# A change to a kernel

A Trainium2 kernel in Tile. Each change is traced through the code before it is run; then its result is given, and at the end why.

## The inputs

From the reference program:

~~~python
D_MODEL = 1024
BATCH = 1
SEQ = 1024
DEPTH = 2
CHUNK = 64
Q_BLOCK = 128
N_EVEN = (DEPTH + 1) // 2
N_ODD = DEPTH // 2
MLA_HEADS = 8
MLA_Q_LORA = 384
MLA_KV_LORA = 256
MLA_NOPE = 64
MLA_ROPE = 32
MLA_V = 64
SB_HEADS = 8
SB_HEAD_DIM = 64
SB_W = SB_HEADS * SB_HEAD_DIM
AB_WIDTH = MLA_HEADS * MLA_V + SB_W
AB_IN = MLA_Q_LORA + MLA_KV_LORA + MLA_ROPE + 3 * SB_W + AB_WIDTH
DIFF_HEADS = 8
DIFF_HEAD_DIM = 64
DIFF_QK = DIFF_HEADS * 2 * DIFF_HEAD_DIM
DIFF_WIDTH = DIFF_HEADS * 2 * DIFF_HEAD_DIM
DIFF_IN = 2 * DIFF_QK + 2 * DIFF_WIDTH
REL_BUCKETS = 32
REL_MAX_DIST = 128
ROPE_THETA = 10000.0
NORM_EPS = 1e-6
SUBLN_EPS = 1e-5
NEG_INF = -1e30
kernel_name = 'hybrid_mla_stickbreak_diffattn_encoder'
_drawn_inputs = setup_inputs
def setup_inputs(seed: int = 0) -> dict:
    key = jax.random.key(seed)
    ks = jax.random.split(key, 24)
    nrm = lambda k, shape, s: jax.random.normal(k, shape, jnp.float32) * s
    D = D_MODEL
    return {
        'x': nrm(ks[0], (BATCH, SEQ, D), 1.0),
        'c': nrm(ks[1], (BATCH, D), 1.0),
        'pos_offset': (jax.random.randint(ks[2], (BATCH,), 0, 64) * CHUNK).astype(jnp.int32),
        'rel_bias_table': nrm(ks[3], (REL_BUCKETS, DIFF_HEADS), 0.5),
        'ada_w': nrm(ks[4], (DEPTH, D, 3 * D), D ** -0.5),
        'ada_b': nrm(ks[5], (DEPTH, 3 * D), 0.01),
        'norm_g': 1.0 + nrm(ks[6], (DEPTH, D), 0.01),
        'final_g': 1.0 + nrm(ks[7], (D,), 0.01),
        'ab_w_in': nrm(ks[8], (N_EVEN, D, AB_IN), D ** -0.5),
        'ab_q_norm_g': 1.0 + nrm(ks[9], (N_EVEN, MLA_Q_LORA), 0.01),
        'ab_kv_norm_g': 1.0 + nrm(ks[10], (N_EVEN, MLA_KV_LORA), 0.01),
        'ab_w_uq': nrm(ks[11], (N_EVEN, MLA_Q_LORA, MLA_HEADS * (MLA_NOPE + MLA_ROPE)), MLA_Q_LORA ** -0.5),
        'ab_w_ukv': nrm(ks[12], (N_EVEN, MLA_KV_LORA, MLA_HEADS * (MLA_NOPE + MLA_V)), MLA_KV_LORA ** -0.5),
        'ab_w_out': nrm(ks[13], (N_EVEN, AB_WIDTH, D), AB_WIDTH ** -0.5),
        'dif_w_in': nrm(ks[14], (N_ODD, D, DIFF_IN), D ** -0.5),
        'dif_lam_q1': nrm(ks[15], (N_ODD, DIFF_HEAD_DIM), 0.1),
        'dif_lam_k1': nrm(ks[16], (N_ODD, DIFF_HEAD_DIM), 0.1),
        'dif_lam_q2': nrm(ks[17], (N_ODD, DIFF_HEAD_DIM), 0.1),
        'dif_lam_k2': nrm(ks[18], (N_ODD, DIFF_HEAD_DIM), 0.1),
        'dif_subln_g': 1.0 + nrm(ks[19], (N_ODD, 2 * DIFF_HEAD_DIM), 0.01),
        'dif_w_out': nrm(ks[20], (N_ODD, DIFF_WIDTH, D), DIFF_WIDTH ** -0.5),
    }
def setup_inputs(seed=0):
    import zlib
    import numpy as np
    out = dict(_drawn_inputs(seed))
    spreads = {}
    factors = {'ada_b': 4.59,
     'norm_g': 8.0,
     'final_g': 34.347,
     'ab_q_norm_g': 8.0,
     'ab_kv_norm_g': 8.0,
     'dif_lam_q1': 4.693,
     'dif_lam_k1': 6.304,
     'dif_lam_q2': 4.985,
     'dif_lam_k2': 8.0,
     'dif_subln_g': 64.0,
     'rel_bias_table': 3.043}
    for name, (base, spread) in spreads.items():
        noise = np.random.default_rng([zlib.crc32(name.encode()), seed]).standard_normal(out[name].shape)
        drawn = base * np.exp(spread * noise) if base else spread * noise
        out[name] = __import__('jax').numpy.asarray(drawn.astype(out[name].dtype))
    for name, factor in factors.items():
        out[name] = (out[name] * factor).astype(out[name].dtype)
    return out
~~~

## The kernel

This version passes the check below. Parts that the changes do not touch are left out, as marked.

~~~python
import math
from contextlib import ExitStack
import numpy as np
import concourse.bass as bass
import concourse.tile as tile
from concourse import mybir
from concourse.masks import make_identity
from concourse._compat import with_exitstack
F32 = mybir.dt.float32
F32R = mybir.dt.float32r
BF16 = mybir.dt.bfloat16
I32 = mybir.dt.int32
AF = mybir.ActivationFunctionType
ALU = mybir.AluOpType
AX = mybir.AxisListType
PSUM = bass.MemoryType.PSUM
DRAM = bass.MemoryType.DRAM
P = 128
D = 1024
S = 1024
KC = D // P
NT = S // P
NB_AB = 22
NEG = -1e30
ORDER = (4, 0, 5, 1, 6, 2, 7, 3)
ORDER_SEQ = (0, 1, 4, 2, 3, 5, 6, 7)
LAM_INIT = 0.8 - 0.6 * math.exp(-0.3)
NREL = 1152
NZB = 4
VB0 = 2
EH = "pool"
EL = "pool"
N_FILL = (3, 3, 2, 3, 2, 3, 4, 4)
QB1 = 3
N_AHEAD = ((0, "vs", 1), (1, "zt", 2), (2, "w_st", 2), (3, "w_st", 2))
SC = "aava"
WLO = ("vec", "vec", "vec", "pool", "pool")
PT1 = 3
MFT = (2, 3)
ZB1 = 2
INV_FREQ = (
# ... lines 42 to 46 left out
BUCKET_STARTS = (
# ... lines 48 to 52 left out
def _two_pi_parts():
    rest = 2.0 * math.pi
    parts = []
    for _ in range(3):
        m, e = math.frexp(rest)
        part = math.ldexp(math.floor(m * 1024.0) / 1024.0, e)
        parts.append(part)
        rest -= part
    parts.append(rest)
    return parts
@with_exitstack
def kernel_body(ctx, tc, a, out):
    nc = tc.nc
    mm = nc.tensor.matmul
    def dma(dst, src):
        dst = dst.bitcast(F32) if dst.dtype == F32R else dst
        src = src.bitcast(F32) if src.dtype == F32R else src
        return nc.sync.dma_start(dst, src)
    const = ctx.enter_context(tc.tile_pool(name="const", bufs=1))
    wpool = ctx.enter_context(tc.tile_pool(name="wpool", bufs=2))
    rpool = ctx.enter_context(tc.tile_pool(name="rpool", bufs=16))
    dram = ctx.enter_context(tc.tile_pool(name="dram", bufs=1, space=DRAM))
    ps_s = ctx.enter_context(tc.tile_pool(name="ps_s", bufs=3, space=PSUM))
    ps_t = ctx.enter_context(tc.tile_pool(name="ps_t", bufs=2, space=PSUM))
    ps_v = ctx.enter_context(tc.tile_pool(name="ps_v", bufs=1, space=PSUM))
    ps_d = ctx.enter_context(tc.tile_pool(name="ps_d", bufs=2, space=PSUM))
    def res(name, dt=F32R):
        return rpool.tile([P, S], dt, name=name, tag="res")
    def s_bank():
        return ps_s.tile([P, 512], F32, name="sc", tag="sc")
    def t_bank():
        return ps_t.tile([P, 512], F32, name="tr", tag="tr")
    def v_bank():
        return ps_v.tile([P, 512], F32, name="pv", tag="pv")
    def d_bank():
        return ps_d.tile([P, 512], F32, name="psd", tag="psd")
    zs_d = dram.tile([4, P, S], F32, name="zs_d")
    yh_d = [dram.tile([8, P, S], F32, name=f"yh{i}_d") for i in range(2)]
    yl_d = [dram.tile([8, P, S], F32, name=f"yl{i}_d") for i in range(2)]
    cqh_d = dram.tile([3, P, S], F32, name="cqh_d")
    cql_d = dram.tile([3, P, S], F32, name="cql_d")
    ckh_d = dram.tile([2, P, S], F32, name="ckh_d")
    ckl_d = dram.tile([2, P, S], F32, name="ckl_d")
    tq_d = dram.tile([2, P, S], F32, name="tq_d")
    rq_d = dram.tile([NT, P], F32, name="rq_d")
    rkv_d = dram.tile([NT, P], F32, name="rkv_d")
    krot_d = dram.tile([P, S], F32, name="krot_d")
    xp_d = dram.tile([S, D], F32, name="xp_d")
    x1_d = dram.tile([S, D], F32, name="x1_d")
    rel_r = dram.tile([8, NREL], F32, name="rel_r")
    rel_d = dram.tile([8, 24, NREL], F32, name="rel_d")
    rin_d = dram.tile([8, NT, P], F32, name="rin_d")
    rst_d = dram.tile([8, NT, P], F32, name="rst_d")
    gate_d = dram.tile([2, D], F32, name="gate_d")
    smalls = const.tile([P, 82], F32, name="smalls")
# ... lines 108 to 110 left out
    identf = const.tile([P, P], F32, name="identf")
    make_identity(nc, identf)
    identb = const.tile([P, P], BF16, name="identb")
    make_identity(nc, identb)
    ones_sq = const.tile([P, P], F32, name="ones_sq")
    nc.gpsimd.memset(ones_sq, 1.0)
    ones = ones_sq[:, 0:1]
    mask_sb = const.tile([P, P], BF16, name="mask_sb")
# ... lines 119 to 121 left out
    mask_ch = const.tile([P, P], BF16, name="mask_ch")
    nc.gpsimd.memset(mask_ch, 0.0)
    nc.gpsimd.memset(mask_ch[0:64, 64:128], NEG)
    modc = [const.tile([P, 16], F32, name=f"modc{i}") for i in range(2)]
    gsc = [const.tile([P, 8], F32, name=f"gsc{i}") for i in range(2)]
    c_act = const.tile([P, 8], F32, name="c_act")
    neglam = const.tile([P, 1], F32, name="neglam")
    subgl = const.tile([P, 1], F32, name="subgl")
    def sub(eng, out_, x_, y_):
        return (nc.vector if eng == "vec" else nc.gpsimd).tensor_tensor(out_, x_, y_, op=ALU.subtract)
    def split(hi, lo, src, eng_hi="act", eng_lo="vec"):
        if eng_hi == "act":
            nc.scalar.copy(hi, src)
        else:
            (nc.vector if eng_hi == "vec" else nc.gpsimd).tensor_copy(hi, src)
        return sub(eng_lo, lo, src, hi.bitcast(F32))
    def wprep(src, n=1024, eng_hi="act", eng_lo="pool", alloc=None):
        st = wpool.tile([P, 1024], F32, name="w_st", tag="w_st")
        dma(st[:, :n], src)
        alloc = alloc or (lambda name: wpool.tile([P, 1024], F32R, name=name, tag=name))
        hi, lo = alloc("w_hi"), alloc("w_lo")
        split(hi[:, :n], lo[:, :n], st[:, :n], eng_hi, eng_lo)
        return hi[:, :n], lo[:, :n]
    def mm3(ps, sh, sl, mh, ml, start, stop):
        mm(ps, sh, mh, start=start, stop=False)
        mm(ps, sh, ml, start=False, stop=False)
        mm(ps, sl, mh, start=False, stop=stop)
    def dense_fm(w, rhs, evac, bank=None):
        wh, wl = (t.rearrange("p (k c) -> p k c", c=P) for t in w)
        nk = len(rhs)
        for half in range(2):
            ps = (bank or d_bank)()
            sl = slice(half * 512, half * 512 + 512)
            for k in range(nk):
                mm3(ps, wh[:, k, :], wl[:, k, :], rhs[k][0][:, sl], rhs[k][1][:, sl], k == 0, k == nk - 1)
            evac(ps, half, sl)
    def rstd_cols(pool, ss, n, scale, eps, name, extra=None, bufs=2):
        h, r, t = (pool.tile([P, n], F32, name=name + x, tag=name + x, bufs=bufs) for x in "hrt")
        if extra is None:
            nc.vector.tensor_scalar(h, ss, scale, eps, op0=ALU.mult, op1=ALU.add)
        else:
            nc.vector.scalar_tensor_tensor(t, extra, eps, extra, op0=ALU.mult, op1=ALU.mult)
            nc.vector.scalar_tensor_tensor(h, ss, scale, t, op0=ALU.mult, op1=ALU.add)
        ri = r.bitcast(I32)
        nc.vector.tensor_scalar(ri, h.bitcast(I32), 1, None, op0=ALU.logical_shift_right)
        nc.vector.tensor_scalar(ri, ri, -1, 0x5F3759DF, op0=ALU.mult, op1=ALU.add)
        nc.vector.tensor_scalar(h, h, -0.5, None, op0=ALU.mult)
        for _ in range(3):
            nc.vector.tensor_mul(t, r, r)
            nc.vector.tensor_mul(t, t, h)
            nc.vector.scalar_tensor_tensor(r, t, 1.5, r, op0=ALU.add, op1=ALU.mult)
        return r
    def row_out(pool, cols, n, dst, bank):
        tr = bank()
        nc.tensor.transpose(tr[0:n, 0:P], cols, identf)
        row = pool.tile([16, P], F32, name="row", tag="row", bufs=2)
        nc.vector.tensor_copy(row[0:n], tr[0:n, 0:P])
        dma(dst, row[0:n])
    def row_bc(src, n):
        o = src.rearrange("(o t) p -> o (t p)", o=1)
        if src.shape[0] == NT:
            return o.to_broadcast([n, S])
        return o.rearrange("o (b x) -> o b x", b=2).to_broadcast([n, 2, 256])
    def cols_bc(dg, cols, bank):
        ps = bank()
        for n in range(4):
            sl = slice(n * P, n * P + P)
            nc.vector.tensor_scalar(dg[:, sl], identf, cols[:, n:n + 1], None, op0=ALU.mult)
            mm(ps[:, sl], ones_sq, dg[:, sl], start=True, stop=True)
        return ps
    def row_sums(tile_of, nt, bank):
        ps = bank()
        for t in range(nt):
            mm(ps[:, t:t + 1], tile_of(t), ones, start=True, stop=True)
        return ps[:, 0:nt]
    def modulate(pool, hT, layer, k, sl, src, eng_hi, eng_lo, tag="hf", bufs=3):
        hf = pool.tile([P, 512], F32, name="hf", tag=tag, bufs=bufs)
        nc.scalar.activation(hf, src, AF.Identity, scale=gsc[layer][:, k:k + 1], bias=modc[layer][:, k:k + 1])
        return split(hT[k][0][:, sl], hT[k][1][:, sl], hf, eng_hi, eng_lo)
    def mod_finish(layer):
        nc.vector.tensor_scalar(gsc[layer], modc[layer][:, 8:16], 1.0, None, op0=ALU.add)
        nc.vector.tensor_mul(gsc[layer], gsc[layer], ng[:, layer * 8:layer * 8 + 8])
    def z_evac(z, func, scale):
        def evac(ps, half, sl):
            nc.scalar.activation(z[:, sl], ps, func, scale=scale)
            if func == AF.Sigmoid:
                nc.vector.tensor_mul(z[:, sl], z[:, sl], ps)
            else:
                nc.vector.scalar_tensor_tensor(z[:, sl], z[:, sl], 1.0, ps, op0=ALU.add, op1=ALU.mult)
        return evac
    def v_evac(vs, scale=None):
        def evac(ps, half, sl):
            if scale is None:
                nc.scalar.copy(vs[:, sl], ps)
            else:
                nc.vector.tensor_mul(vs[:, sl], ps, scale[:, sl])
        return evac
    def v_rows(vs, hi, lo, n):
        for g in range(2):
            tr = t_bank()
            for j in range(4):
                nc.tensor.transpose(tr[:, j * P:(j + 1) * P], vs[:, (4 * g + j) * P:(4 * g + j + 1) * P], identf)
            src = tr.rearrange("p (t e d) -> p t e d", t=4, e=n)
            nc.scalar.copy(hi(g), src)
            sub("vec", lo(g), src, hi(g).bitcast(F32))
    def v_pair(vs, vt):
        v_rows(vs, lambda g: vt[:, 4 * g:4 * g + 4, 0::3, :], lambda g: vt[:, 4 * g:4 * g + 4, 1:3, :], 2)
    def pieces(i):
        L = P * (i + 1)
        if i < 4:
            return [(0, L, max(256, L))]
        return [(0, 512, 512), (512, L - 512, max(256, L - 512))]
    def scores(i, pairs, mask):
        q = slice(i * P, i * P + P)
        got = []
        for lo_, n, nn in pieces(i):
            ps = s_bank()
            diag = mask is not None and lo_ <= i * P < lo_ + n
            for m, (st, mv) in enumerate(pairs):
                mm(ps[:, :nn], st[:, q], mv[:, lo_:lo_ + nn], start=m == 0, stop=not diag and m == len(pairs) - 1)
            if diag:
                mm(ps[:, i * P - lo_:i * P - lo_ + P], identb, mask, start=False, stop=True)
            got.append((ps[:, :n], slice(lo_, lo_ + n)))
        return got
    def transpose_chunk(c, pa, pb):
        tiles = []
        for j in range(c + 1):
            tr = t_bank()
            lo_ = 0 if j < c else P
            if j < c:
# ... lines 252 to 255 left out
            th = pools["pt"].tile([P, 512], F32R, name="pt_h", tag="pt_h")
            tl = pools["pt"].tile([P, 512], F32R, name="pt_l", tag="pt_l")
# ... lines 258 to 263 left out
    def pv_chunk(dst, tiles, passes):
        n = len(tiles)
        for j, tt in enumerate(tiles):
            for m in range(2):
                kb = 2 * j + 1 - m
                ps_ = passes(kb)
                for x, (st, w) in enumerate(ps_):
                    mm(dst, st, tt[w][:, m * 256:m * 256 + 256],
                       start=j == 0 and m == 0 and x == 0,
                       stop=j == n - 1 and m == 1 and x == len(ps_) - 1)
    def run_heads(weights_fn, passes, done, mid=None, seq=False):
        pt = {}
        pv = None
        order, mids, turns = (ORDER_SEQ, (4, 7), (2, 5, 6, 7)) if seq else (ORDER, (3, 7), (2, 3, 6, 7))
        for idx, i in enumerate(order):
# ... lines 279 to 281 left out
            if idx in turns:
# ... lines 283 to 285 left out
                if n % 2 == 0:
                    pv = v_bank()
                tiles = transpose_chunk(c, pt[2 * c], pt[2 * c + 1])
                pv_chunk(pv[:, b * 256:b * 256 + 256], tiles, passes)
                if n % 2 == 1:
                    done(pv, n // 2)
    def w_tile(i):
        if i < 4:
            return pools["pw"].tile([P, 512], F32, name="f0", tag="f0", bufs=2)
        return pools["pw"].tile([P, 1024], F32, name="g0", tag="g0", bufs=3)
    def u_tile(i):
        if i < 4:
            return pools["pu"].tile([P, 514], F32, name="f1", tag="f1", bufs=2)
        return pools["pu"].tile([P, 1026], F32, name="g1", tag="g1", bufs=2)
    def qk_dense(w, hT, b_t, bank=None):
        a_t = pools["qk"].tile([P, S], F32R, name="qk_a", tag="qk_a")
        k_t = pools["qk"].tile([P, S], F32R, name="qk_k", tag="qk_k")
        def evac(ps, half, sl):
            split(a_t[:, sl], k_t[:, sl], ps, "act", "vec")
        dense_fm(w, hT, evac, bank)
        dma(b_t[0:64], k_t[0:64])
        dma(k_t[0:64], a_t[64:128])
        dma(a_t[64:128], a_t[0:64])
        return a_t, b_t, k_t
    def zero_lo(n, pool):
        ts = [pool.tile([P, S], F32R, name=f"qk_b{j}", tag=f"qk_b{j}", bufs=1) for j in range(n)]
        for t_ in ts:
            nc.gpsimd.memset(t_[64:128].bitcast(F32), 0.0)
        return ts
    def half_passes(vt, e):
        st = lambda kb: vt[:, kb, 2 * e:2 * e + 2, :].rearrange("p s d -> p (s d)")
        return lambda kb: [(st(kb), 0), (st(kb), 1)]
    def par_view(ap, par, seq=False):
        if seq:
            return halves(ap[:, 512 * par:512 * par + 512])
        return ap.rearrange("p (b c x) -> p c b x", b=2, c=2)[:, par]
    def halves(ap):
        return ap.rearrange("p (b x) -> p b x", b=2)
    def col(i, seq=False):
        return i if seq else (i // 2) % 2 * 4 + i // 4 * 2 + i % 2
    def put_y(layer, blk, par, y, keep, pool, tag_h, tag_l, bufs):
        if keep is not None:
            split(halves(keep[par][0]), halves(keep[par][1]), y, "act", "vec")
            return
        yh = pool.tile([P, 512], F32R, name="yh", tag=tag_h, bufs=bufs)
        yl = pool.tile([P, 512], F32R, name="yl", tag=tag_l, bufs=bufs)
        split(halves(yh), halves(yl), y, "act", "pool")
        dma(par_view(yh_d[layer][blk], par), halves(yh))
        dma(par_view(yl_d[layer][blk], par), halves(yl))
    def keep_y():
        return [(pools["qk"].tile([P, S], F32R, name="y_h", tag="qk_a")[:, :512],
                 pools["qk"].tile([P, S], F32R, name="y_l", tag="qk_k")[:, :512]) for _ in range(2)]
    def finish_half(pool, pv, par, e, ot, seq=False):
        mine = slice(0, 64) if e == 0 else slice(64, 128)
        other = slice(64, 128) if e == 0 else slice(0, 64)
        cp = pool.tile([P, 512], F32, name="cp", tag="cp", bufs=1)
        nc.scalar.copy(cp[mine], pv[other])
        nc.vector.tensor_tensor(par_view(ot, par, seq)[mine], halves(pv)[mine], halves(cp)[mine], op=ALU.add)
    def load_wo(layer, half, f2s, alloc, gate, eng):
        wo = {}
        for f2 in f2s:
            st = wpool.tile([P, 1024], F32, name="w_st", tag="w_st")
# ... lines 348 to 357 left out
    def load_y(layer, t, f0, n, pool=None):
        yt = []
        for src, nm in ((yh_d[layer], "hi"), (yl_d[layer], "lo")):
            if pool is None:
                y_ = wpool.tile([P, 1024], F32R, name="w_" + nm, tag="w_" + nm)
            else:
                y_ = pool.tile([P, 4 * P], F32R, name="y_" + nm, tag="y_" + nm, bufs=2)
            y_ = y_.rearrange("p (f c) -> p f c", c=P)[:, :n, :]
            dma(y_, src[f0:f0 + n, :, t * P:t * P + P].rearrange("f p c -> p f c"))
            yt.append(y_)
        return {f0 + j: (yt[0][:, j, :], yt[1][:, j, :]) for j in range(n)}
    def rows_of(y2, t, f, seq=False):
        o = col(t, seq) % 4 * P
        return {f: tuple(y_[:, o:o + P] for y_ in y2[col(t, seq) // 4])}
    def cycle_bank():
        cyc[0] += 1
        return (s_bank, s_bank, s_bank, d_bank, d_bank)[cyc[0] % 5]()
    def out_half(ys, wo, fs, x_, xr, bank):
        ps = bank()
        for n, f in enumerate(fs):
            mm3(ps, ys[f][0], ys[f][1], wo[f][0], wo[f][1], n == 0, n == len(fs) - 1)
        nc.vector.tensor_tensor(x_, ps, xr, op=ALU.add)
    def load_gate(pool, layer, half, tag="gate", bufs=1):
        g = pool.tile([P, 512], F32, name="gate", tag=tag, bufs=bufs)
        dma(g, gate_d[layer:layer + 1, half * 512:half * 512 + 512].to_broadcast([P, 512]))
        return g
    pools = {}
    cyc = [0]
    FIN_BANK = (t_bank, s_bank)
    NLD = 6
    hT = [(res(f"h0h{k}"), res(f"h0l{k}")) for k in range(KC)]
    with tc.tile_pool(name="a0", bufs=1, reuse_waits="tile") as a0:
        sgc = a0.tile([P, 8], F32, name="sgc")
        nc.scalar.activation(sgc, c_sb, AF.Sigmoid)
        nc.vector.tensor_mul(c_act, c_sb, sgc)
        cb = a0.tile([P, D], F32, name="cb", tag="cs")
        dma(cb, a["c"].to_broadcast([P, D]))
        csg = a0.tile([P, D], F32, name="csg", tag="junkd")
        nc.scalar.activation(csg, cb, AF.Sigmoid)
        nc.vector.tensor_mul(cb, cb, csg)
        ada_st = {}
        def ada_load(k):
            ada_st[k] = a0.tile([P, 2, D], F32, name="ada_st", tag="ld", bufs=NLD)
            return dma(ada_st[k].rearrange("p i d -> p (i d)"), a["ada_t"][k - 1] if k else a["ada_0"])
        def wide(name, tag):
            return a0.tile([P, S], F32, name=name, tag=tag, bufs=4)
        def x_load(g):
            ts = []
            for t in range(4 * g, 4 * g + 4):
                xt = wide("xt", "ab"[g])
                dma(xt, a["x"][t * P:t * P + P, :])
                ts.append(xt)
            return ts
        def x_norm(xts):
            ss = a0.tile([P, 4], F32, name="ss", tag="ss", bufs=2)
            for j, xt in enumerate(xts):
                junk = a0.tile([P, D], F32, name="junk", tag="junk")
                nc.scalar.activation(junk, xt, AF.Square, accum_out=ss[:, j:j + 1])
            rs = rstd_cols(a0, ss, 4, 1.0 / D, 1e-6, "rc")
            for j, xt in enumerate(xts):
                if SC[j] == "a":
                    nc.scalar.activation(xt, xt, AF.Copy, scale=rs[:, j:j + 1])
                else:
                    last = nc.vector.tensor_scalar(xt, xt, rs[:, j:j + 1], None, op0=ALU.mult)
            return last
        def dots(st):
            m = a0.tile([P, 2], F32, name="adm", tag="adm", bufs=4)
            for n in range(2):
                junk = a0.tile([P, D], F32, name="junkd", tag="junkd")
                nc.vector.tensor_tensor_reduce(junk, st[:, n, :], cb, op0=ALU.mult, op1=ALU.add, scale=1.0, scalar=0.0,
                                               accum_out=m[:, n:n + 1])
            return m
        def ada_block(k):
            m = dots(ada_st[k]) if k else a0_ps
            nc.vector.tensor_tensor(modc[0][:, k::8], m, adab[:, k:16:8], op=ALU.add)
            return nc.vector.scalar_tensor_tensor(gsc[0][:, k:k + 1], modc[0][:, 8 + k:9 + k], 1.0, ng[:, k:k + 1],
                                                  op0=ALU.add, op1=ALU.mult)
        def x_mod(g, k, xts, lo):
            tr = t_bank()
            for j in range(4):
                nc.tensor.transpose(tr[:, j * P:(j + 1) * P], xts[j][:, k * P:(k + 1) * P], identf)
            hf = a0.tile([P, 512], F32, name="hf", tag="hf", bufs=3)
            sl = slice(g * 512, g * 512 + 512)
            nc.scalar.activation(hf, tr, AF.Identity, scale=gsc[0][:, k:k + 1], bias=modc[0][:, k:k + 1])
            hi = nc.scalar.copy(hT[k][0][:, sl], hf)
            return sub(lo, hT[k][1][:, sl], hf, hT[k][0][:, sl].bitcast(F32)), hi
        in_a0 = lambda tag, bufs: (lambda t_: (lambda name: t_[:, 0 if name == "w_hi" else 1, :]))(
            a0.tile([P, 2, 1024], F32R, name="wl", tag=tag, bufs=bufs))
        wl = []
        def w_load(b):
            alloc = (lambda name: wpool.tile([P, 1024], F32R, name=name, tag=name)) if b < 2 else \
                in_a0("acc", 1) if b == 2 else in_a0("ld", NLD)
            hi, lo = alloc("w_hi"), alloc("w_lo")
            st = wpool.tile([P, 1024], F32, name="w_st", tag="w_st") if b < 2 else wide("wst", "b")
            dma(st, a["w0"][16 + b])
            split(hi, lo, st, "act", WLO[b])
            wl.append(tuple(t_.rearrange("p (k c) -> p k c", c=P) for t_ in (hi, lo)))
        x0 = x_load(0)
        ada_load(0)
        a0_ps = v_bank()[:, 0:2]
        st0 = ada_st[0].rearrange("p i d -> p (i d)").rearrange("p (k i c) -> p k i c", i=2, c=P)
        for n in range(2):
            for k in range(KC):
                mm(a0_ps[:, n:n + 1], st0[:, k, n, :], c_act[:, k:k + 1], start=k == 0, stop=k == KC - 1)
        normed = x_norm(x0)
        with tc.issue_after(normed.ins):
            known = ada_block(0)
            x_mod(0, 0, x0, "vec")
            with tc.issue_after(known.ins):
                for b in (0, 1):
                    w_load(b)
# ... lines 469 to 473 left out
        loaded = ada_load(3)
        with tc.issue_after(loaded.ins):
            x1 = x_load(1)
        fb = [s_bank(), s_bank(), s_bank(), d_bank(), d_bank()]
        for k in range(KC):
            if k + 1 < KC:
                known = ada_block(k + 1)
                _, done = x_mod(0, k + 1, x0, "vec")
                if k + 4 < KC:
                    held = ada_load(k + 4)
            if k == 2:
                with tc.issue_after(known.ins), tc.issue_after(done.ins):
                    x_norm(x1)
            for b in range(5):
                mm3(fb[b], wl[b][0][:, k, :], wl[b][1][:, k, :], hT[k][0][:, :512], hT[k][1][:, :512], k == 0, k == KC - 1)
        sqt = {}
        def latent_evac(b, half, ps):
            sl = slice(half * 512, half * 512 + 512)
            if b % 2 == 0:
                sqt[half, b // 2] = wide("lsq", "ab"[half])
            gain, hi_d, lo_d, j = (qg, cqh_d, cql_d, b) if b < 3 else (kvg, ckh_d, ckl_d, b - 3)
            nc.scalar.activation(sqt[half, b // 2][:, b % 2 * 512:b % 2 * 512 + 512], ps, AF.Square)
            lh = a0.tile([P, 512], F32R, name="lat_h", tag="lat_h", bufs=2)
            ll = a0.tile([P, 512], F32R, name="lat_l", tag="lat_l", bufs=2)
            nc.scalar.activation(lh, ps, AF.Copy, scale=gain[:, j:j + 1])
            nc.vector.scalar_tensor_tensor(ll, ps, gain[:, j:j + 1], lh.bitcast(F32), op0=ALU.mult, op1=ALU.subtract)
            dma(hi_d[j][:, sl], lh)
            return dma(lo_d[j][:, sl], ll)
        for k in range(KC):
            ready, _ = x_mod(1, k, x1, "vec")
        for b in range(5):
            latent_evac(b, 0, fb[b])
        for b in range(5):
            ps = (s_bank, d_bank)[b % 2]()
            for k in range(KC):
                mm3(ps, wl[b][0][:, k, :], wl[b][1][:, k, :], hT[k][0][:, 512:], hT[k][1][:, 512:], k == 0, k == KC - 1)
            latent_evac(b, 1, ps)
        with tc.issue_after(ready.ins):
            pos_i = a0.tile([P, 1], I32, name="pos_i")
            dma(pos_i, a["pos"].to_broadcast([P, 1]))
            pos_f = a0.tile([P, 1], F32, name="pos_f")
            nc.vector.tensor_copy(pos_f, pos_i)
            ar = a0.tile([P, S], F32, name="ar", tag="ld", bufs=NLD)
            dma(ar, a["arange"].to_broadcast([P, S]))
            cs = a0.tile([P, S], F32, name="cs", tag="cs")
            nred = a0.tile([P, S], F32, name="nred", tag="junkd")
# ... lines 520 to 526 left out
            nc.vector.tensor_scalar(ar, ar, -3.1415925, None, op0=ALU.max)
            nc.scalar.activation(cs, ar, AF.Sin, scale=cst[:, 3:4])
            lamt = a0.tile([P, 4, 64], F32, name="lamt", tag="ld", bufs=NLD)
            dma(lamt.rearrange("p n d -> p (n d)"), a["lam"].to_broadcast([P, 256]))
            lj = a0.tile([P, 2, 64], F32, name="lj")
            nc.vector.tensor_mul(lj, lamt[:, 0::2, :], lamt[:, 1::2, :])
            le = a0.tile([P, 2], F32, name="le")
# ... lines 534 to 538 left out
        tab = a0.tile([32, 8], F32, name="tab")
        dma(tab, a["tab"])
        rows = a0.tile([8, NREL], F32, name="rows", tag="junk")
        for s3 in range(3):
            cl = slice(s3 * 384, s3 * 384 + 384)
            oh = a0.tile([32, 512], F32, name="oh", tag="hf", bufs=3)
            dma(oh[:, :384], a["onehot"][:, cl])
            ps = t_bank()
            mm(ps[0:8, :384], tab, oh[:, :384], start=True, stop=True)
            nc.scalar.mul(rows[:, cl], ps[0:8, :384], 8.0)
        dma(rel_r, rows)
        gt = a0.tile([P, 16], F32, name="gt")
        def ada_rest():
            bias = adab.rearrange("p (i n) -> p i n", n=8)
            for n in range(2):
                dst, b_ = ((gt, bias[:, 2::3, :]), (modc[1], bias[:, 3:5, :]))[n]
                dst = dst.rearrange("p (i n) -> p i n", n=8)
                for k in range(KC):
                    st = a0.tile([P, 2, D], F32, name="ada_st", tag="ld", bufs=NLD)
                    dma(st.rearrange("p i d -> p (i d)"), a["ada_r"][n, k])
                    nc.vector.tensor_tensor(dst[:, :, k], dots(st), b_[:, :, k], op=ALU.add)
                    yield k
        rest = ada_rest()
        def more(n):
            with tc.issue_after(ready.ins):
                for _ in range(n):
                    next(rest, None)
        def latent_norm(b0, n, row_d):
            part = lambda half, b: sqt[half, b // 2][:, b % 2 * 512:b % 2 * 512 + 512]
            for half in range(2):
                for b in range(b0 + 1, b0 + n):
                    nc.gpsimd.tensor_tensor(part(half, b0), part(half, b0), part(half, b), op=ALU.add)
            ss = row_sums(lambda t: part(t // 4, b0)[:, t % 4 * P:t % 4 * P + P], NT, v_bank)
            r = rstd_cols(a0, ss, NT, 1.0 / (n * P), 1e-6, "rl")
            row_out(a0, r, NT, row_d, v_bank)
        krt = wide("krt", "b")
        def kr_evac(ps, half, sl):
            nc.vector.tensor_mul(krt[:, sl], ps, cs[:, sl])
        latent_norm(0, 3, rq_d)
        latent_norm(3, 2, rkv_d)
        rqb = wide("rqb", "b")
        dma(rqb, row_bc(rq_d, P))
        more(3)
        te = wide("te", "a")
        nc.vector.tensor_copy(te[0:64], rqb[0:64])
        nc.vector.tensor_mul(te[64:128], rqb[64:128], cs[64:128])
        dma(tq_d[0], te)
        to = wide("to", "a")
        nc.vector.tensor_mul(to[0:64], rqb[0:64], cs[0:64])
        nc.vector.tensor_copy(to[64:128], rqb[64:128])
        dma(tq_d[1], to)
        with tc.issue_after(held.ins):
            wkr = wprep(a["w0"][21])
        dense_fm(wkr, hT, kr_evac, s_bank)
        more(2)
        krc = wide("krc", "b")
        for qd in range(4):
            o = qd ^ 1
            nc.scalar.copy(krc[32 * qd:32 * qd + 32], krt[32 * o:32 * o + 32])
        nc.gpsimd.tensor_tensor(krt, krt, krc, op=ALU.add)
        dma(krot_d, krt)
        more(2)
        for h in range(8):
            dma(rel_d[h], rel_r[h:h + 1, :].to_broadcast([24, NREL]))
        for b in range(NZB):
            z = wide("zb", "a")
            with tc.issue_after(held.ins):
                wz = wprep(a["w0"][8 + 4 + b])
            dense_fm(wz, hT, z_evac(z, AF.Sigmoid, 1.0), s_bank)
            dma(zs_d[b], z)
            more(4)
        more(16)
        row_out(a0, gt, 16, gate_d.rearrange("i (n p) -> (i n) p", p=P), t_bank)
        mod_finish(1)
    at0 = ExitStack()
    enter = lambda st, name, bufs, side="left": st.enter_context(
        tc.tile_pool(name=name, bufs=bufs, side=side, reuse_waits="tile"))
    pools["qk"] = enter(at0, "qk0", 2, "right")
    qkp = pools["qk"]
    atb = ExitStack()
    pools["pw"] = enter(atb, "pw0", 2)
    pools["pt"] = enter(atb, "pt0", 3)
    yp = enter(atb, "yp0", 2)
    mp = enter(atb, "mp", 1)
    sbp = ExitStack()
    pools["pu"] = enter(sbp, "pu0", 2)
    zp = enter(sbp, "zp0", 2)
    def v_tiles():
        vs = yp.tile([P, S], F32, name="vs", tag="vs", bufs=1)
        vt = yp.tile([P, NT, 4, 64], F32R, name="vt", tag="vt", bufs=VB0)
        return vs, vt
    qb = zero_lo(2, zp)
    for pr in range(4):
        ot = yp.tile([P, S], F32, name="ot", tag="ot", bufs=1)
        vs, vt = v_tiles()
        qk = [qk_dense(wprep(a["w0"][2 * pr]), hT, qb[0])]
        dense_fm(wprep(a["wv0"][pr]), hT, v_evac(vs))
        v_pair(vs, vt)
        zt = zp.tile([P, S], F32, name="zt", tag="zt")
        for e in range(2):
            a_t, b_t, k_t = qk[e]
            def sb_weights(i):
                L = P * (i + 1)
                u, w = u_tile(i), w_tile(i)
                nc.gpsimd.memset(u[:, L:L + 1], 1.0)
                for ps, sl in scores(i, [(a_t, k_t), (b_t, k_t)], mask_sb):
                    nc.scalar.activation(u[:, sl], ps, AF.Sigmoid, scale=-0.125)
                    nc.scalar.activation(w[:, sl], ps, AF.Sigmoid, scale=0.125)
                ur = u[:, 0:L][:, ::-1]
                nc.vector.tensor_tensor_scan(ur, ur, ur, 1.0, op0=ALU.mult, op1=ALU.bypass)
                nc.vector.tensor_mul(w[:, :L], w[:, :L], u[:, 1:L + 1])
                return w
            run_heads(sb_weights, half_passes(vt, e), lambda pv, par: finish_half(yp, pv, par, e, ot))
            if e == 0:
                qk.append(qk_dense(wprep(a["w0"][2 * pr + 1]), hT, qb[1]))
                dense_fm(wprep(a["w0"][8 + pr]), hT, z_evac(zt, AF.Sigmoid, 1.0))
        if pr < 4 - NZB:
            zm = zp.tile([P, S], F32, name="zt", tag="zt")
            dense_fm(wprep(a["w0"][12 + NZB + pr]), hT, z_evac(zm, AF.Sigmoid, 1.0))
            dma(zs_d[NZB + pr], zm)
        nc.gpsimd.tensor_mul(ot, ot, zt)
        for par in range(2):
# ... lines 661 to 671 left out
    rkv = mp.tile([P, S], F32, name="rkv", tag="rkv")
    dma(rkv, row_bc(rkv_d, P))
    for b in range(3):
        cq.append((res(f"cqh{b}"), res(f"cql{b}")))
# ... lines 676 to 678 left out
    for e in range(2):
        dma(tq[e], tq_d[e])
    kst = [(res(f"ksh{e}"), res(f"ksl{e}")) for e in range(2)]
    rr = (slice(64, 128), slice(0, 64))
    nr = (slice(0, 64), slice(64, 128))
    for half in range(2):
        sl = slice(half * 512, half * 512 + 512)
        kr_t = mp.tile([P, 512], F32, name="kr_t", tag="mq_f", bufs=2)
# ... lines 687 to 689 left out
    wo_alloc = lambda n: wop.tile([P, S], F32R, name=n, tag="wo")
    def rows_part(half, wo, fs, src):
        sl = slice(half * 512, half * 512 + 512)
        for t in range(NT):
            ys = load_y(0, t, fs[0], len(fs), mf)
            xr = mf.tile([P, 512], F32, name="xr", tag="xr", bufs=2)
            dma(xr, src[t * P:t * P + P, sl])
            out_half(ys, wo, fs, xr, xr, d_bank)
            dma(xp_d[t * P:t * P + P, sl], xr)
            yield
    def fill():
        for half in range(2):
            yield from rows_part(half, load_wo(0, half, (2, 3), wo_alloc, load_gate(mf, 0, half, "xr", 2), nc.gpsimd), (4, 5, 6, 7), a["x"])
        yield from rows_part(0, wo_a, (0, 1, 2), xp_d)
    filler = fill()
    y_last = None
    def mla_prep(h):
        pr, e = divmod(h, 2)
        qh_ = qkp.tile([P, S], F32R, name="mq_h", tag="qk_a")
        ql_ = qkp.tile([P, S], F32R, name="mq_l", tag="qk_k")
        def q_evac(ps, half, sl):
            qt = mp.tile([P, 512], F32, name="mq_f", tag="mq_f", bufs=2)
            nc.vector.tensor_mul(qt, ps, tq[e][:, sl])
            split(qh_[:, sl], ql_[:, sl], qt, "act", "pool")
        def kn_evac(ps, half, sl):
            knp = mp.tile([P, 512], F32, name="kn_f", tag="mq_f", bufs=2)
            nc.vector.tensor_mul(knp, ps, rkv[:, sl])
            for e_ in range(2):
                split(kst[e_][0][nr[e_], sl], kst[e_][1][nr[e_], sl], knp[nr[e_]], "act", "pool")
        if e == 0:
            pair["wq"] = wprep(a["wuq"][pr], 768, EH, EL)
        dense_fm([w[:, e * 384:e * 384 + 384] for w in pair["wq"]], cq, q_evac)
        if e == 0:
            pair["ot"] = yp.tile([P, S], F32, name="ot", tag="ot", bufs=1)
            vs, pair["vt"] = v_tiles()
            wkv = wprep(a["wukv"][pr], 512, EH, EL)
            dense_fm([w[:, 0:256] for w in wkv], ck, v_evac(vs, rkv))
            dense_fm([w[:, 256:512] for w in wkv], ck, kn_evac)
            v_pair(vs, pair["vt"])
            pair["zt"] = mf.tile([P, S], F32, name="zt", tag="zt", bufs=1)
            dma(pair["zt"], zs_d[pr])
        return qh_, ql_
    pair = {}
    prep = mla_prep(0)
    for h in range(8):
# ... lines 735 to 743 left out
        lst = mp.tile([P, NT], F32, name="lst", tag="lst", bufs=2)
        lst2 = mp.tile([P, 4], F32, name="lst2", tag="lst2", bufs=2)
        def mla_weights(i):
            w = w_tile(i)
            st = mp.tile([P, 3], F32, name="st", tag="st", bufs=4)
# ... lines 749 to 761 left out
        def mla_mid(par):
            c1 = slice(4 * par, 4 * par + 4)
            rl = mp.tile([P, 4], F32, name="rl", tag="rl", bufs=2)
# ... lines 765 to 767 left out
            elif par == 1:
                nc.vector.tensor_tensor(lst[:, 4:8], lst[:, 4:8], lst2, op=ALU.add)
            nc.vector.reciprocal(rl, lst[:, c1])
            row_out(mp, rl, 4, rin_d[h, c1], t_bank)
            rb = mp.tile([P, 512], F32, name="rb", tag="rb", bufs=1)
            dma(halves(rb)[nr[e]], row_bc(rin_d[h, c1], 64))
            z_ = par_view(zt, par, seq)
            nc.gpsimd.tensor_tensor(z_[nr[e]], halves(rb)[nr[e]], z_[nr[e]], op=ALU.mult)
        def mla_done(pv, par):
            finish_half(yp, pv, par, e, ot, seq)
            if e == 1:
                z_, o_ = par_view(zt, par, seq), par_view(ot, par, seq)
                nc.vector.tensor_tensor(o_, o_, z_, op=ALU.mult)
                put_y(0, pr, par, o_, y_last, yp, "yh", "yl", 1)
# ... lines 782 to 787 left out
    wo_b = load_wo(0, 1, (0, 1), wo_alloc, load_gate(mf, 0, 1, "xr", 2), nc.gpsimd)
    hT = [(res(f"h1h{k}"), res(f"h1l{k}")) for k in range(KC)]
    xs = {}
    ssq = [mp.tile([P, 4], F32, name=f"ss{g}") for g in range(2)]
    def e_load(t):
        ys = load_y(0, t, 0, 3, mf if t % 4 in MFT else None)
        ys.update(rows_of(y_last, t, 3, True))
        return ys
    def e_left(t, bank):
        sl = slice(0, 512)
        out_half(rows_of(y_last, t, 3, True), wo_a, (3,), xs[t][:, sl], xs[t][:, sl], bank)
    def e_right(t, ys, bank):
        sl = slice(512, 1024)
        out_half(ys, wo_b, (0, 1, 2, 3), xs[t][:, sl], xs[t][:, sl], bank)
    def e_square(t, junk):
        dma(x1_d[t * P:t * P + P, :], xs[t])
        nc.scalar.activation(junk, xs[t], AF.Square, accum_out=ssq[t // 4][:, t % 4:t % 4 + 1])
    def e_norm(pool, ts):
        g, j = divmod(ts[0], 4)
        n = len(ts)
        rs = rstd_cols(pool, ssq[g][:, j:j + n], n, 1.0 / D, 1e-6, f"rd{n}", bufs=1)
        for t in ts:
            r = rs[:, t - ts[0]:t - ts[0] + 1]
            if t % 2:
                nc.scalar.activation(xs[t], xs[t], AF.Copy, scale=r)
            else:
                nc.vector.tensor_scalar(xs[t], xs[t], r, None, op0=ALU.mult)
    def e_mod(g, ks, bank, *hf):
        for k in ks:
            tr = bank()
            for j in range(4):
                nc.tensor.transpose(tr[:, j * P:(j + 1) * P], xs[4 * g + j][:, k * P:(k + 1) * P], identf)
            modulate(hf[0], hT, 1, k, slice(g * 512, g * 512 + 512), tr, "vec", "pool" if k % 2 else "vec", *hf[1:])
    xs[0] = yp.tile([P, D], F32, name="x1_0", tag="vs", bufs=1)
    xv = yp.tile([P, 2, D], F32, name="x1_v", tag="vt", bufs=VB0)
    xs[1], xs[2] = xv[:, 0, :], xv[:, 1, :]
    xs[3] = mp.tile([P, D], F32, name="x1_3", tag="rkv")
    junk = wpool.tile([P, 1024], F32, name="junk", tag="w_st")
# ... lines 826 to 834 left out
    with tc.tile_pool(name="c0", bufs=1, reuse_waits="tile") as c0:
        junk = c0.tile([P, D], F32, name="junk")
        e_norm(c0, range(4))
        for t in range(4, 8):
            xs[t] = c0.tile([P, D], F32, name=f"x1_{t}")
            dma(xs[t], xp_d[t * P:t * P + P, :])
            e_right(t, ys[t], s_bank)
        for t in range(4, 8):
            e_left(t, s_bank)
            e_square(t, junk)
        e_mod(0, range(KC), d_bank, c0)
        e_norm(c0, range(4, 7))
        e_norm(c0, range(7, 8))
        e_mod(1, range(KC), t_bank, c0)
    at0.close()
    at1 = ExitStack()
# ... lines 851 to 859 left out
    for h in range(8):
        bank = s_bank if h == 0 else d_bank
        comps = []
        for c in range(2):
            comps.append(qk_dense(wprep(a["w1"][2 * h + c]), hT, qb[nq % QB1], bank))
            nq += 1
            if c == 0:
                vs = yp.tile([P, S], F32, name="vs", tag="vs")
                dense_fm(wprep(a["wv1"][h]), hT, v_evac(vs), bank)
                zt = yp.tile([P, S], F32, name="zt", tag="zt", bufs=ZB1)
                dense_fm(wprep(a["w1"][16 + h]), hT, z_evac(zt, AF.Tanh, 0.5), bank)
        v_t = yp.tile([P, NT, 2, 128], F32R, name="v_t", tag="v_t")
        v_rows(vs, lambda g: v_t[:, 4 * g:4 * g + 4, 0:1, :], lambda g: v_t[:, 4 * g:4 * g + 4, 1:2, :], 1)
        tz = yp.tile([P, S], F32, name="tz", tag="tz")
        rel = rel_d[h]
        dma(tz, bass.AP(tensor=rel.tensor, offset=rel.offset + 127, ap=[[NREL - 16, 8], [NREL - 1, 16], [1, S]]))
        nc.gpsimd.memset(tz[0:64, 960:1024], NEG)
        lst = yp.tile([P, NT], F32, name="lst", tag="lst", bufs=2)
        lst2 = yp.tile([P, 4], F32, name="lst2", tag="lst2", bufs=2)
        fin = []
        seq = h == 7
        def diff_weights(i):
            L = P * (i + 1)
            c1 = col(i, seq)
            st = yp.tile([P, 10], F32, name="st", tag="st", bufs=4)
# ... lines 885 to 903 left out
        rb = yp.tile([P, S], F32, name="rb", tag="rb")
        if h == 7:
            y_last = keep_y()
        def diff_finish(pars):
            n, c0_ = 4 * len(pars), 4 * pars[0]
            bank = v_bank if h < 7 else FIN_BANK[pars[0]]
            ss = row_sums(lambda c: fin[pars[c // 4]][:, c % 4 * P:c % 4 * P + P], n, bank)
            r = rstd_cols(yp, ss, n, 1.0 / P, 1e-5, f"rf{n}", extra=lst[:, c0_:c0_ + n])
            if h == 7:
                z_ = par_view(zt, pars[0], seq)
                nc.vector.tensor_tensor(z_, z_, halves(cols_bc(rb[:, 512 * pars[0]:512 * pars[0] + 512], r, bank)), op=ALU.mult)
                put_y(1, h, pars[0], z_, y_last, yp, "ov", "sq", 2)
                return
            row_out(yp, r, n, rst_d[h, c0_:c0_ + n], bank)
            for par in pars:
                dma(par_view(rb, par), row_bc(rst_d[h, 4 * par:4 * par + 4], P))
                z_ = par_view(zt, par)
                nc.gpsimd.tensor_tensor(z_, z_, par_view(rb, par), op=ALU.mult)
                put_y(1, h, par, z_, None, yp, "ov", "sq", 2)
        def diff_done(pv, par):
            ov = yp.tile([P, 512], F32, name="ov", tag="ov", bufs=2)
            nc.scalar.copy(ov, pv)
            sq = yp.tile([P, 512], F32, name="sq", tag="sq", bufs=2)
# ... lines 927 to 940 left out
    for pair_ in (N_AHEAD[0:2], N_AHEAD[2:4]):
        ys = {}
        for t, tag, bufs in pair_:
            ys[t] = load_y(1, t, 0, 6)
            ahead[t] = (wpool if tag == "w_st" else yp).tile([P, D], F32, name="xa", tag=tag, bufs=bufs)
# ... lines 946 to 951 left out
    with tc.tile_pool(name="e0", bufs=1, reuse_waits="tile") as e0:
        fg = e0.tile([P, D], F32, name="fg")
        dma(fg, a["final_g"].to_broadcast([P, D]))
        for t in range(NT):
            if t in ahead:
                xr, f0 = ahead[t], 6
            else:
                f0 = 0
                xr = e0.tile([P, D], F32, name="xr", tag="xr", bufs=4)
# ... lines 961 to 963 left out
            xn = e0.tile([P, D], F32, name="xn", tag="xn", bufs=3)
            ss = e0.tile([P, 2], F32, name="ss", tag="ss", bufs=2)
            junk = e0.tile([P, D], F32, name="junk", tag="junk", bufs=1)
            for half in range(2):
                sl = slice(half * 512, half * 512 + 512)
                out_half(ys, wo[half], range(f0, 8), xn[:, sl], xr[:, sl], d_bank if t in ahead else cycle_bank)
                nc.scalar.activation(junk[:, sl], xn[:, sl], AF.Square, accum_out=ss[:, half:half + 1])
            s1 = e0.tile([P, 1], F32, name="s1", tag="s1", bufs=2)
            nc.vector.tensor_tensor(s1, ss[:, 0:1], ss[:, 1:2], op=ALU.add)
            r = rstd_cols(e0, s1, 1, 1.0 / D, 1e-6, "rg")
            for half in range(2):
                sl = slice(half * 512, half * 512 + 512)
# ... lines 976 to 978 left out
def _layout(inputs):
    f = {k: np.asarray(v) for k, v in inputs.items()}
    def blk(w):
        k = w.shape[0] // P
        return w.reshape(k, P, w.shape[1]).transpose(1, 0, 2).reshape(P, -1)
    def wo_blk(w):
        return w.reshape(4, 2, P, 2, 512).transpose(3, 0, 2, 1, 4).reshape(2, 4, P, 1024)
    def cols(v):
        return v.reshape(-1, P).T
    def rows(w):
        return w.transpose(2, 3, 1, 0).reshape(8, P, 2 * D)
# ... lines 990 to 995 left out
    blocks += [np.concatenate([kr, sw(kr), kr, sw(kr)], axis=1)]
    w0 = np.stack([blk(b) for b in blocks])
    wv0 = np.stack([blk(vs[:, b * P:b * P + P]) for b in range(4)])
    uq = f["ab_w_uq"][0].reshape(384, 8, 96)
# ... lines 1000 to 1025 left out
    arrays = {
# ... lines 1027 to 1033 left out
        "smalls": np.concatenate([cols(f["c"][0]), cst, cols(f["ada_b"][0]), cols(f["ada_b"][1]), cols(f["norm_g"][0]),
                                  cols(f["norm_g"][1]), cols(f["ab_q_norm_g"][0]), cols(f["ab_kv_norm_g"][0]),
                                  cols(f["dif_subln_g"][0])], axis=1),
        "w0": w0, "wv0": wv0, "wuq": wuq, "wukv": wukv, "wo0": wo_blk(f["ab_w_out"][0]),
        "w1": np.stack(b1), "wv1": np.stack([blk(v[:, P * i:P * i + P]) for i in range(8)]),
        "wo1": wo_blk(f["dif_w_out"][0]),
# ... lines 1040 to 1043 left out
def kernel(**inputs):
    import concourse.bacc as bacc
    from concourse.bass_utils import run_bass_kernel_spmd
    arrays = _layout(inputs)
    nc = bacc.Bacc("TRN2", target_bir_lowering=False, num_devices=1)
    aps = {}
    for name, arr in arrays.items():
        aps[name] = nc.dram_tensor(f"in_{name}_dram", arr.shape, mybir.dt.from_np(arr.dtype), kind="ExternalInput").ap()
    out = nc.dram_tensor("out_0_dram", (S, D), F32, kind="ExternalOutput").ap()
    with tile.TileContext(nc, schedule_with_timeline_sim=True) as tc:
        kernel_body(tc, aps, out)
    r = run_bass_kernel_spmd(nc, [{f"in_{n}_dram": arr for n, arr in arrays.items()}], core_ids=[0])
    return np.asarray(r.results[0]["out_0_dram"]).reshape(1, S, D)
~~~

## The check

Each version is built for the chip and then run in the instruction-level simulator with its race detector on. The run must end, and the outputs must be finite and agree with the reference within bounds. A version can fail by a data race, a semaphore race, a deadlock, NaN or inf, wrong values, a read of memory that it has not written, or a refusal by the build. The simulator fills memory that was never written with NaN and refuses most reads of bytes that still belong to an earlier tile. Tile gives a tile its slot at its first write; tiles of one tag take their slots in the order in which the code first writes them, while other ready work may be reordered; a deadlock over slots is found when the kernel is built.

## Change 1, to the kernel above

~~~diff
--- before.py
+++ after.py
@@ -560,7 +560,7 @@
                     yield k
         rest = ada_rest()
         def more(n):
-            with tc.issue_after(ready.ins):
+            with tc.issue_after(turned.ins):
                 for _ in range(n):
                     next(rest, None)
         def latent_norm(b0, n, row_d):
@@ -572,13 +572,17 @@
             r = rstd_cols(a0, ss, NT, 1.0 / (n * P), 1e-6, "rl")
             row_out(a0, r, NT, row_d, v_bank)
         krt = wide("krt", "b")
+        turned = None
         def kr_evac(ps, half, sl):
-            nc.vector.tensor_mul(krt[:, sl], ps, cs[:, sl])
+            nonlocal turned
+            turned = nc.vector.tensor_mul(krt[:, sl], ps, cs[:, sl])
+        with tc.issue_after(held.ins):
+            wkr = wprep(a["w0"][21])
+        dense_fm(wkr, hT, kr_evac, s_bank)
         latent_norm(0, 3, rq_d)
         latent_norm(3, 2, rkv_d)
         rqb = wide("rqb", "b")
         dma(rqb, row_bc(rq_d, P))
-        more(3)
         te = wide("te", "a")
         nc.vector.tensor_copy(te[0:64], rqb[0:64])
         nc.vector.tensor_mul(te[64:128], rqb[64:128], cs[64:128])
@@ -587,9 +591,6 @@
         nc.vector.tensor_mul(to[0:64], rqb[0:64], cs[0:64])
         nc.vector.tensor_copy(to[64:128], rqb[64:128])
         dma(tq_d[1], to)
-        with tc.issue_after(held.ins):
-            wkr = wprep(a["w0"][21])
-        dense_fm(wkr, hT, kr_evac, s_bank)
         more(2)
         krc = wide("krc", "b")
         for qd in range(4):
~~~

### Trace

1. Hunks in order.
 - `more`: the edge target becomes `turned.ins` in place of `ready.ins`. It affects the vector instructions of `ada_rest` (`dots` and the bias add).
 - `turned = None`, with `nonlocal turned` in `kr_evac`: each of two evacuations of `krt` rebinds it.
 - `wkr` and its `dense_fm` move above both `latent_norm` calls (tags `w_st`, `w_hi`, `w_lo`; two `s_bank` tiles; `krt` in tag `b`).
 - `more(3)` is removed.
 - The old `wkr` and `dense_fm` lines are removed after `to`.

2. Is the name bound before use? `turned` is a local of `kernel_body`, since a `with` opens no scope, so `nonlocal` is legal. The first `more` call is now `more(2)` after `dma(tq_d[1], to)`. `dense_fm` has by then called `kr_evac` for half 0 and half 1, so `turned` is the half 1 `tensor_mul`, not None. Closed by the moved `dense_fm` line.

3. Does the generator still finish? `ada_rest` yields 2 × 8 = 16 times. The calls give 2 + 2 + 4·4 + 16 = 36 steps, against 39 before. The loop alone reaches 20, and `more(16)` exhausts it before `row_out(a0, gt, ...)` and `mod_finish(1)`. Closed by the counts.

4. Tag `b`, 4 slots. The `lsq` tiles of half 1 number three (`b` = 0, 2, 4). First writes afterwards were `rqb`, `krt`, `krc` and are now `krt`, `rqb`, `krc`. `krt` takes the fourth slot, whose older owner is an input or weight staging tile with earlier readers. `rqb` needs one `lsq` slot: `latent_norm(0, 3)` and `latent_norm(3, 2)` read those tiles and need neither `rqb` nor `krt`. Tag `a` has three `lsq` tiles, then `te`, then `to`, in unchanged order. No cycle here.

5. Weight slots and banks. `wkr` is the third user of `w_hi`/`w_lo` (2 slots) and waits for the matmuls of `wl[0]`, traced earlier. `dense_fm` takes s banks after the second-half latents; the norms use `v_bank`. `issue_after(held.ins)` concerns the sync queue, where `held` is a load traced long before. Closed.

6. What does `turned` itself need? `turned = nc.vector.tensor_mul(krt[:, sl], ps, cs[:, sl])` reads `cs`. Its writer is `nc.scalar.activation(cs, ar, AF.Sin, scale=cst[:, 3:4])`. The tile is `cs = a0.tile([P, S], F32, name="cs", tag="cs")`, in a pool with `bufs=1`. Who held that slot earlier? `cb = a0.tile([P, D], F32, name="cb", tag="cs")`. Tag `cs` has one slot, so the Sin activation cannot take it until `cb` is released, after every accessor of `cb`.

7. Which accesses of `cb` remain? `dots` has `nc.vector.tensor_tensor_reduce(junk, st[:, n, :], cb, ...)`. `ada_block(1..7)` calls it early, and `ada_rest` calls it 16 more times: `dst[:, :, k], dots(st), b_[:, :, k]`. Each of the 16 contains two reads of `cb`, 32 in all. They are traced after `cs` but name the older tile, so they count among its accessors.

8. Did the earlier version have a cycle? There `more` tied these reads to `ready`, the last vector subtraction of `x_mod(1, k, x1, "vec")`, which does not read `cs`. The reads need `ld` slots: `ar` keeps one of 6 until the Sin, leaving five to rotate; `lamt` has its own readers. Tag `junkd` passes from `nred` once its range-reduction readers finish. Those 32 reads could run, `cb` was released, `cs` was written, then `te` and `krt` followed. Tracing order did not matter, as the scheduler can move ready work.

9. The new version, first trip: the `n=0, k=0` step inside `more(2)` puts `dots` behind `turned`, both on the vector engine. A middle trip, `n=1, k=0`, and the last, `n=1, k=7`, do the same. The chain is: `dots` reads `cb` → must follow `turned` → reads `cs` → Sin write of `cs` → slot release of `cb` → all accessors of `cb`, including these `dots`. That closes on itself. No reordering helps, since every link is a required edge or the one-slot release.

10. Could hidden lines break the chain? Lines 520-526 and 534-538 are left out between the `cs` allocation and `tab`. The printed lines show neither a rebinding of `cb` nor another slot, and `dots` takes `cb` by that name. The verdict rests on the printed allocations.

11. Other places, briefly. `te` and `to` also read `cs`, but they are not needed by `dots`. `krot_d` and `tq_d` keep their writers. The removed `more(3)` takes no data away. No new operand is illegal: `krt` is a vector write to SBUF with one PSUM input.

12. Weighing: names, counts, tag `b` and banks hold. The single-slot tag `cs` shared by `cb` and `cs`, combined with the new edge, is certain on every schedule. The forecast is that scheduling stops at the `cs` slot, found as a deadlock when the kernel is built.

Verdict before the run: it deadlocks (chance of passing: 4 in 100).

### Result

The version deadlocked.

~~~text
DeadlockException: Deadlock detected!
Tile cs_815 (needed by I-827, InstActivation from kernel.py::528) is waiting for a slot of tag 'cs' (without tag= or offset=, a tile's tag is its name) of pool 'a0' (bufs=1); all of that tag's slots are held by cb_149.
Tile ada_st_1110 (needed by I-1111, InstDMACopy from kernel.py::70) is waiting for a slot of tag 'ld' of pool 'a0' (bufs=6); all of that tag's slots are held by ada_st_1001, ada_st_1016, ada_st_1024, ada_st_1102, ada_st_993, ar_813.
Tile ckh0_4541 (needed by I-4543, InstDMACopy from kernel.py::70) is waiting for a slot of tag 'res' of pool 'rpool' (bufs=16); all of that tag's slots are held by h0h0_127, h0h1_129, h0h2_131, h0h3_133, h0h4_135, h0h5_137, h0h6_139, h0h7_141, h0l0_128, h0l1_130, h0l2_132, h0l3_134, h0l4_136, h0l5_138, h0l6_140, h0l7_142.
Tile w_hi_1231 (needed by I-1233, InstTensorCopy from kernel.py::134) is waiting for a slot of tag 'w_hi' (without tag= or offset=, a tile's tag is its name) of pool 'wpool' (bufs=2); all of that tag's slots are held by w_hi_1043, w_hi_1137.
Tile w_st_1420 (needed by I-1421, InstDMACopy from kernel.py::70) is waiting for a slot of tag 'w_st' (without tag= or offset=, a tile's tag is its name) of pool 'wpool' (bufs=2); all of that tag's slots are held by w_st_1229, w_st_1323.
Tile sc_1074 (needed by I-1075, InstMatmult from kernel.py::146) is waiting for a slot of tag 'sc' (without tag= or offset=, a tile's tag is its name) of pool 'ps_s' (bufs=3); all of that tag's slots are held by sc_1047, sc_865, sc_891.
If the tiles on a line above must be live at the same time, raise bufs= for their tag or give some of them another tag.
  line 1054, in kernel: with tile.TileContext(nc, schedule_with_timeline_sim=True) as tc:
~~~

## Trying a fix

Steps 6, 7 and 9 already found this: the Sin write I-827 needs cs_815, while cb_149 holds the one slot of tag `cs` in pool `a0`. The `ld` line shows `ar_813` still waiting for that Sin. The sine table needs a slot no held `dots` keeps.

~~~diff
--- before.py
+++ after.py
@@ -516,5 +516,5 @@
             ar = a0.tile([P, S], F32, name="ar", tag="ld", bufs=NLD)
             dma(ar, a["arange"].to_broadcast([P, S]))
-            cs = a0.tile([P, S], F32, name="cs", tag="cs")
+            cs = a0.tile([P, S], F32, name="cs", tag="acc", bufs=1)
             nred = a0.tile([P, S], F32, name="nred", tag="junkd")
             nc.vector.tensor_scalar(ar, ar, pos_f, cst[:, 0:1], op0=ALU.add, op1=ALU.mult)
~~~

Tag `acc` is 8 KiB per partition and its printed owner is `wl[2]`, last read by the second-half latent matmuls, which need neither `cs` nor `turned`. The 4 KiB table fits there without new space, and `cb` can stay until the last `dots`. The edge to `turned` and the moved `dense_fm` remain. The remaining risk is another user of `acc` in a left-out line, or a later slot fault that this one hid; both look small. Chance of passing: 88 in 100.

The patched version passed the check.

The run confirms that the moved table builds and passes with `more` still behind `turned`, though the patched version was not run on a chip. The patch cures the fault and keeps the whole change. The first write of `cs` no longer waits for the last read of `cb`; it waits for the last matmul that reads `wl[2]`. No left-out user of `acc` stopped the build. No other printed place needs mending.

## Why change 1 failed

The deciding rule comes from the code's `bufs=1` and the message: a tile waits for its slot until every access of the old holder is done, including accesses traced later. A required edge must therefore not make one of those accesses follow a reader of the waiting tile. Before the change, the anchor `ready`, a subtraction in `x_mod(1, k, x1, "vec")` that reads no `cs`, kept the late reads of `cb` free to run.

On a chip. The build stops while the instructions are being ordered, so no program exists and nothing reaches a chip.

The trace in hindsight. The forecast was right, and by the real cause. Step 9 decided it, building on the shared slot in step 6 and the 32 late reads in step 7.

Two wordings in step 3 are false. It says "The loop alone reaches 20". The loop gives 4 × 4 = 16 and reaches 20 only with the two earlier `more(2)` calls. It also says that `more(16)` exhausts the generator. Those 20 calls already exceed its 16 yields, so it ends inside the loop and `more(16)` does nothing. The conclusion that all 16 steps finish before `row_out(a0, gt, ...)` stands.

Step 10 left open whether omitted lines rebind `cb` or free the slot. The message settles that the slot was still held. The patched version bears the cause out: with only the tag of `cs` changed, it passes.

To carry over. When an `issue_after` anchor is moved to a later instruction, follow that anchor's operands back to their slots. If the anchor, or anything it depends on, needs a slot that cannot be freed before the delayed instructions have run, the build deadlocks. Here the tag had one slot, and its holder was a tile that they read.
